# A change to a kernel

A Trainium2 kernel in raw Bass. Each change is traced through the code before it is run; then its result is given, and at the end why.

## The inputs

From the reference program:

~~~python
D_MODEL = 1024
BATCH = 1
SEQ = 256
DEPTH = 2
CHUNK = 64
HEAD_DIM = 128
MIX_WIDTH = D_MODEL
RET_WIDTH = MIX_WIDTH // 2
SB_WIDTH = MIX_WIDTH - RET_WIDTH
N_RET_HEADS = RET_WIDTH // HEAD_DIM
N_SB_HEADS = SB_WIDTH // HEAD_DIM
D_FF = ((8 * D_MODEL // 3 + 255) // 256) * 256
SB_BLOCK = 128
ROPE_BASE = 10000.0
EPS = 1e-6
IN_WIDTHS = (RET_WIDTH, RET_WIDTH, RET_WIDTH, RET_WIDTH, SB_WIDTH, SB_WIDTH, SB_WIDTH)
IN_WIDTH = sum(IN_WIDTHS)
IN_SPLITS = tuple(int(c) for c in np.cumsum(IN_WIDTHS)[:-1])
HEAD_DIM_2 = 64
ROPE_THETA = 10000.0
NEG_INF = -1e30
Q_BLOCK = 128
MLA_HEADS = 8
MLA_Q_RANK = 256
MLA_KV_RANK = 128
MLA_NOPE_DIM = 64
MLA_ROPE_DIM = 32
MLA_V_DIM = 64
DIL_PATTERNS = ((128, 1), (512, 4), (2048, 16))
DIL_HEADS_PER_GROUP = 4
DIL_HEADS = DIL_HEADS_PER_GROUP * len(DIL_PATTERNS)
BAND_BLOCK = 128
NA_HEADS = 8
NA_KH = 8
NA_KW = 16
GRID_W = 64
N_BRANCH = 3
D_FF_2 = -(-(8 * D_MODEL) // (3 * 256)) * 256
B_COLS = 3 * DIL_HEADS * HEAD_DIM_2
def setup_inputs(seed=0):
    out = dict(first_inputs(seed))
    for name, value in second_inputs(seed + 1).items():
        if name != "x":
            out[name + "_2"] = value
    return out
def setup_inputs(seed=0):
    import zlib
    import numpy as np
    out = dict(_drawn_inputs(seed))
    spreads = {}
    factors = {'ret_norm_g': 4.667,
     'sb_norm_g': 2.686,
     'g_mix_2': 8.0,
     'g_q_2': 8.0,
     'g_kv_2': 8.0,
     'rpb_2': 3.756,
     'g_ffn_2': 5.224,
     'g_final_2': 5.465}
    for name, (base, spread) in spreads.items():
        noise = np.random.default_rng([zlib.crc32(name.encode()), seed]).standard_normal(out[name].shape)
        drawn = base * np.exp(spread * noise) if base else spread * noise
        out[name] = __import__('jax').numpy.asarray(drawn.astype(out[name].dtype))
    for name, factor in factors.items():
        out[name] = (out[name] * factor).astype(out[name].dtype)
    return out
~~~

## The kernel

This version passes the check below. Parts that the changes do not touch are left out, as marked.

~~~python
from contextlib import ExitStack
import numpy as np
import concourse.bass as bass
from concourse import mybir
F32 = mybir.dt.float32
F32R = mybir.dt.float32r
BF16 = mybir.dt.bfloat16
ALU = mybir.AluOpType
ACT = mybir.ActivationFunctionType
AX = mybir.AxisListType.X
P = 128
D = 1024
SEQ = 256
NT = SEQ // P
# ... lines 15 to 18 left out
LOWEST = -3e38
# ... lines 20 to 22 left out
FFI = FF // 256
# ... lines 24 to 27 left out
A_QK = A_NOPE + A_ROPE
A_SCALE = A_QK ** -0.5
# ... lines 30 to 36 stand in the diff
TURN_ENDING = {steps[-1]: u for u, steps in enumerate(TURNS)}
TURN_AT = {{1: 2, 19: 18, 21: 20, 23: 21}.get(m, m): u for m, u in TURN_ENDING.items()}
TRANSPOSES_FIRST = [*range(8, 17), *range(18, 24)]
SCORES_AT = {15: (TURN_ENDING[17], TURN_ENDING[19]), 17: (), 18: (TURN_ENDING[21], TURN_ENDING[23]), 20: (), 21: ()}
# ... lines 41 to 46 left out
PROJ, ACC, TR = 0, 2, 6
PER_LAYER = {
# ... lines 49 to 60 left out
    "gate_low": (11, 11), "gate_ready": (11, 11), "tanh_ready": (11, 11), "up_low": (11, 11),
    "a_ready": (11, 11), "ah_ready": (11, 11), "al_ready": (11, 11), "end_ready": (1, 1), "end_high": (1, 1), "end_low": (1, 1), "diag_ready": (1, 1), "row_full": (1, 1), "row_ready": (1, 1),
# ... lines 63 to 69 stand in the diff
CREDIT = {"piece_used": RING, "x_ready": 4, "tr_free": 1, "proj_free_0": 1, "proj_free_1": 1,
          "xl_ready": 1, "o_free": 1}
BLOCK_1, BETWEEN_BLOCKS, BLOCK_2, END = range(4)
class Layer:
    def __init__(self, block, number):
        self.block, self.number = block, number
# ... lines 76 to 79 left out
class Signal:
    def __init__(self, sem, name):
        self.sem, self.name = sem, name
        self.per = PER_LAYER[name]
        self.credit = CREDIT.get(name, 0)
        self.between = BETWEEN.get(name, 0)
    def by(self, layer, n):
        one, two = self.per
        base = {
            BLOCK_1: lambda: layer.number * one,
            BETWEEN_BLOCKS: lambda: DEPTH * one,
            BLOCK_2: lambda: layer.number * two + (DEPTH * one + self.between),
            END: lambda: DEPTH * (one + two) + self.between,
        }[layer.block]()
        return self.sem, base + n + self.credit
# ... lines 95 to 99 left out
        if layer.block in (BETWEEN_BLOCKS, END):
# ... lines 101 to 111 left out
def block2_transposes():
# ... lines 113 to 120 left out
    at, where = 0, {}
    for stage, n in order:
# ... lines 123 to 126 left out
TR2 = block2_transposes()
def build(nc, weights, x_in, gains1, gains2, g_mid, g_final, consts, masks, rpb, out):
    ctx = ExitStack()
    with ctx:
        def sb(name, shape, dt=F32):
            return ctx.enter_context(nc.sbuf_tensor(name, shape, dt))
# ... lines 133 to 139 left out
        xh, xl = xhl[:, :, 0, :], xhl[:, :, 1, :]
        ah = sb("ah", [P, 3, SEQ], F32R)
        al = sb("al", [P, 3, SEQ], F32R)
        work = sb("work", [P, 6144])
        arena = sb("arena", [P, 15360])
        ident = sb("ident", [P, P])
# ... lines 146 to 152 stand in the diff
        rms_mid = sb("rms_mid", [P, NT])
        stat = sb("stat", [P, 64])
        rms = sb("rms", [P, 24])
        one_root = sb("one_root", [P, 1])
# ... lines 157 to 159 left out
        den = sb("den", [P, 40])
        rden = sb("rden", [P, 8])
        psum = ctx.enter_context(nc.psum_tensor("psum", [P, 8, 512], F32))
        def bank(n):
            return psum[:, n, :]
        def part(buf, at, *shape):
            n = int(np.prod(shape))
            v = buf[:, at:at + n]
            if len(shape) == 2:
                v = v.rearrange("p (a b) -> p a b", b=shape[1])
            if len(shape) == 4:
                v = v.rearrange("p (a b c d) -> p a b c d", b=shape[1], c=shape[2], d=shape[3])
            if len(shape) == 3:
                v = v.rearrange("p (a b c) -> p a b c", b=shape[1], c=shape[2])
            return v
# ... lines 175 to 183 left out
        stage = [part(work, 4096, NT, 512), part(work, 5120, NT, 512)]
# ... lines 185 to 192 left out
        pr0, pr1 = part(arena, 9216, 4, SEQ), part(arena, 10240, 4, P)
        d0, d1 = part(arena, 10752, 4, SEQ), part(arena, 11776, 4, P)
        rope_r = part(arena, 12288, 2, NT, 128)
        neg_tri, neg_ones = part(arena, 12800, P), part(arena, 12928, P)
# ... lines 197 to 208 stand in the diff
        biased_b = [part(arena, 3072, 512), part(work, 2048, 512)]
        prob_b = [part(arena, 12800, 512), part(work, 3072, 512)]
        prob_t_b = [part(arena, 13824, 1024), part(work, 4096, 1024)]
        biased_c = [part(arena, 3072, 1024), part(arena, 4096, 1024)]
        prob_c = [part(arena, 5120, 1024), part(arena, 6144, 1024)]
        fin = part(arena, 0, NT, D)
        y_flat = y[:, :, :].rearrange("p a b -> p (a b)")
        y_t = {"a": part(y_flat, 0, 4, SEQ), "b": part(y_flat, 1024, 2, SEQ), "c": part(y_flat, 1536, 4, SEQ)}
        S = {n: Signal(ctx.enter_context(nc.semaphore(n)), n) for n in PER_LAYER}
# ... lines 218 to 220 left out
        proj_free = [S["proj_free_0"], S["proj_free_1"]]
        acc_full, x_ready = S["acc_full"], S["x_ready"]
        tr_full, tr_free, xh_ready, xl_ready = S["tr_full"], S["tr_free"], S["xh_ready"], S["xl_ready"]
# ... lines 224 to 232 left out
        a_ready, ah_ready, al_ready = S["a_ready"], S["ah_ready"], S["al_ready"]
        diag_ready, row_full, row_ready = S["diag_ready"], S["row_full"], S["row_ready"]
        end_ready, end_high, end_low = S["end_ready"], S["end_high"], S["end_low"]
        aq_ready, ak_ready = S["aq_ready"], S["ak_ready"]
# ... lines 237 to 243 stand in the diff
        consts_loaded = ctx.enter_context(nc.semaphore("consts_loaded"))
        ident_loaded = ctx.enter_context(nc.semaphore("ident_loaded"))
# ... lines 246 to 264 left out
        dve_outside = ctx.enter_context(nc.semaphore("dve_outside"))
        select_turns = ctx.enter_context(nc.semaphore("select_turns"))
# ... lines 267 to 275 stand in the diff
            if q < DEPTH * N1:
                return Layer(BLOCK_1, q // N1), q % N1
            return Layer(BLOCK_2, (q - DEPTH * N1) // N2), (q - DEPTH * N1) % N2
# ... lines 279 to 298 left out
        def step_kind(m):
            return "abc"[m // 8], (m % 8) // 4, m % 4
        def transposed_b(m):
            return prob_t_b[1 if m in (8, 9, 14, 15) else 0]
        def transposed(m):
            kind, _, j = step_kind(m)
# ... lines 305 to 312 stand in the diff
            first = 8 * pair_in_c(u) if step_kind(TURNS[u][0])[0] == "c" else 0
            return smax[:, first + a:first + b]
        def prob_of(u):
# ... lines 316 to 321 stand in the diff
        def _(sp):
            def x_columns(a, b, loaded):
                for t in range(NT):
                    sp.dma_start(x[:, t, a:b], x_in[t * P:(t + 1) * P, a:b]).then_inc(loaded, 16)
# ... lines 326 to 329 left out
            def next_piece(q):
                n = width(*layer_of(q))
                sp.wait_ge(split_ready.sem, q - RING + 1)
                if q < 2 * RING:
                    sp.sem_inc(raw_full[q % RING].sem, 16)
                sp.dma_start(raw[:, q % RING, 0:n], weights[q][:, 0:n]).then_inc(raw_full[q % RING].sem, 16)
            def tables(some):
                for dst, src in some:
                    sp.dma_start(dst, src).then_inc(consts_loaded, 16)
            def values_by_parity(L):
                for free in proj_free:
                    sp.wait_ge(*free.by(L, 10))
# ... lines 342 to 347 stand in the diff
            quarters(1, 2)
            x_columns(512, 1024, x_rest_loaded)
# ... lines 350 to 356 left out
            for hf in range(2):
                rows = slice(hf * 64, (hf + 1) * 64)
# ... lines 359 to 363 left out
            sp.dma_start(gain2[:, :, :], gains2).then_inc(gain2_loaded, 16)
            next_piece(RING + 4)
            sp.dma_start(gain_row, g_mid.partition_broadcast(P)).then_inc(final_gain_in, 16)
            sp.dma_start(gain_mid[:, :], g_mid.rearrange("(k p) -> p k", p=P),
                         allow_slow_non_contiguous=True).then_inc(mid_gain_in, 16)
            for q in range(RING + 5, PIECES):
                L, of_layer = layer_of(q)
# ... lines 371 to 376 stand in the diff
                sp.dma_start(out[0, t * P:(t + 1) * P, n * 512:(n + 1) * 512],
                             fin[:, t, n * 512:(n + 1) * 512]).then_inc(out_stored, 16)
            sp.wait_ge(out_stored, 16 * 4)
        @block.tensor
        def _(pe):
# ... lines 382 to 389 left out
            def project(L, q, use, k0, n=512, nk=4, first=True, last=True, left=None, a=0, b=None,
                        done=True, wait=True, slot=None, between=None, left_ready=None, at=None):
# ... lines 392 to 396 left out
                for t in range(NT):
                    if first:
                        pe.wait_ge(*bank_freed(L, use, t))
                    for kk in range(nk):
                        if left_ready is not None and t == 0 and kk % 2 == 0:
                            pe.wait_ge(*xl_ready.by(L, left_ready + kk // 2 + 1))
                        mm = split_product(proj_bank(L, use, t)[:, 0:b - a], *left, k0 + kk, t,
                                           columns(nk, n, kk, a, b), slot,
                                           first and kk == 0, last and kk == nk - 1)
                        if last and kk == nk - 1 and (t == 0 or not done):
                            mm.then_inc(proj_full[t].sem, 1)
                        if between and (t, kk) == (at or (0, nk - 1)):
                            between()
                if done:
                    mm.then_inc(piece_used.sem, 1)
            def transposes(L, n, pairs):
                pe.wait_ge(*tr_free.by(L, max(0, n - 1)))
                for col, src in pairs:
                    w = src.shape[-1]
                    mm = nc.tensor.transpose(psum[0:w, TR + n % 2, col:col + P], src, ident[:, :])
                mm.then_inc(tr_full.sem, 1)
# ... lines 418 to 423 left out
            def norm1(L, groups):
                first = L.block == BLOCK_2 and L.number == 0
# ... lines 426 to 671 left out
            for layer in range(DEPTH):
# ... lines 673 to 685 left out
                pe.wait_ge(*proj_free[1].by(L, 1))
# ... lines 687 to 707 left out
                def keys_t():
# ... lines 709 to 711 left out
                    pe.wait_ge(*proj_free[1].by(L, 7))
# ... lines 713 to 715 left out
                def scores(u):
                    kind = step_kind(TURNS[u][0])[0]
                    if kind == "a":
                        for i, (step, hh) in enumerate(heads_of_turn(u)):
                            _, t, j = step_kind(step)
                            mm = nc.tensor.matmul(bank(ACC + i // 2)[:, (i % 2) * SEQ:(i % 2 + 1) * SEQ],
                                                  aq_t[0:A_QK, 2 * j + hh, t * P:(t + 1) * P],
                                                  ak_t[0:A_QK, 2 * j + hh, :], start=True, stop=True)
                    elif kind == "c":
# ... lines 725 to 732 stand in the diff
                        tq = slice(t * P, (t + 1) * P)
                        for g, at, keys in ((0, 0, slice(0, SEQ)), (1, SEQ, tq), (2, SEQ + P, tq)):
                            tile = 2 * g + j // 2
                            for hh in range(2):
                                rows = slice(64 * hh, 64 * hh + 64)
                                mm = nc.tensor.matmul(bank(ACC + hh)[:, at:at + (P if g else SEQ)],
                                                      b_t[rows, tile, tq], b_t[rows, 6 + tile, keys],
                                                      start=True, stop=True)
                    mm.then_inc(s_full.sem, 1)
# ... lines 742 to 753 stand in the diff
                    if j < 3 or last == 19:
                        return
                    pe.wait_ge(*tr_free.by(L, TR2["pt", u] + len(TURNS[u])))
                    if last == 11:
# ... lines 758 to 763 stand in the diff
                    for m in {"a": range(last - 3, last + 1), "b": (last - 2, last), "c": range(16, STEPS)}[kind]:
# ... lines 765 to 770 stand in the diff
                                for step in (m - 1, m):
                                    jj = step % 4
                                    h = 4 * g + jj
                                    mm = nc.tensor.matmul(
                                        o[64 * (jj % 2):64 * (jj % 2) + 64, (j // 2) * P:(j // 2 + 1) * P],
# ... lines 776 to 782 stand in the diff
                                    mm = nc.tensor.matmul(
                                        o[64 * hh:64 * hh + 64, j * P:(j + 1) * P], v[:, s, h * 64:(h + 1) * 64],
                                        transposed(m)[:, (2 * hh + s) * P:(2 * hh + s + 1) * P],
                                        start=s == 0, stop=s == 1)
                        if j == 3:
                            mm.then_inc(o_full.sem, 1)
# ... lines 789 to 796 left out
                def turn(m):
                    u = TURN_AT[m]
                    if m == 18:
                        pe.wait_ge(*o_free.by(L, 4))
# ... lines 801 to 805 left out
                    if m < 3:
                        pe.wait_ge(*tr_free.by(L, TR2["ak_rest"] + TURNS[u + 1][-1]))
                    if m == 7:
                        pe.wait_ge(*proj_free[1].by(L, 10))
                    if m == 15:
                        pe.wait_ge(*proj_free[1].by(L, 13))
                        pe.wait_ge(*o_free.by(L, 3))
                    for scored in SCORES_AT.get(m, (u + 1,)):
                        scores(scored)
                pe.wait_ge(*tr_free.by(L, TR2["ak"] + 1))
                pe.wait_ge(*proj_free[1].by(L, 8))
                scores(0)
                for m in range(STEPS):
                    q = 11 + m
                    between = None
                    if m == 0:
                        between = lambda: (pe.wait_ge(*proj_free[1].by(L, 8)),
# ... lines 823 to 858 left out
        def _(act):
# ... lines 860 to 1042 left out
            for layer in range(DEPTH):
# ... lines 1044 to 1058 left out
                for t in range(NT):
                    nc.scalar.activation(y[:, t, 0:256], a_tok[:, t, 0:256], ACT.Square,
                                         accum_out=stat[:, 8 + t:9 + t])
                    ins = nc.scalar.activation(y[:, t, 256:384], a_tok[:, t, 256:384], ACT.Square,
                                               accum_out=stat[:, 10 + t:11 + t])
# ... lines 1064 to 1086 left out
                def copy_t(tr, dst):
                    act.wait_ge(*tr_full.by(L, tr + 1))
                    act.wait_ge(*tr_free.by(L, tr))
                    nc.scalar.activation(dst, part(bank(TR + tr % 2), 0, 2, SEQ)[0:A_QK], ACT.Copy)\
                        .then_inc(tr_free.sem, 1)
# ... lines 1092 to 1097 left out
                for hf in range(2):
                    for t in range(NT):
                        full = used(L, 9) if (hf, t) == (1, 1) else \
                            proj_full[t].by(L, 7 + hf if t == 0 else 2)
                        src = part(proj_bank(L, 6 + hf, t), 0, 4, 128)
# ... lines 1103 to 1110 left out
                def softmax_exp(u):
                    kind, t, j = step_kind(TURNS[u][0])
                    act.wait_ge(*max_ready.by(L, u + 1))
                    if kind == "b":
                        for i in range(2):
# ... lines 1116 to 1135 stand in the diff
                split_high(L, 13)
                for m in range(STEPS):
                    q = 11 + m
                    use = (q + 6) // 2
                    if q == 11:
                        unit_out(L, 8, 11, 9, bv_tok, lambda t: rms[:, t:t + 1])
                        copy_t(TR2["ak_rest"] + 2, ak_t[0:A_QK, 6:8, :])
                    elif q == 13:
# ... lines 1144 to 1155 stand in the diff
                            act.wait_ge(*(used(L, q) if t else proj_full[0].by(L, use + 1)))
                            nc.scalar.activation(gates[:, (q - 21) // 2, t, :], bank(PROJ + t), ACT.Tanh,
# ... lines 1158 to 1173 stand in the diff
                        copy_out(L, use, 0, proj_full[0].by(L, use + 1), [(bv_tok[:, 0, 512:768], bank(PROJ)[:, 0:256])],
                                 rms[:, 0:1])
                    for u in SOFTMAX_AT.get(m, (TURN_AT[m] + 1,) if m in TURN_AT and m != 2 else ()):
                        softmax_exp(u)
                    if m == 18:
                        act.wait_ge(*used(L, 9))
                        act.wait_ge(*o_free.by(L, 4))
                        nc.scalar.activation(ah[:, 0:2, :], y_t["b"], ACT.Copy).then_inc(xh_ready.sem, 1)
                    if m == 19:
                        act.wait_ge(*used(L, 30))
                        act.wait_ge(*o_free.by(L, 2))
                        for k in (0, 2):
                            nc.scalar.activation(xh[:, k:k + 2, :], y_t["a"][:, k:k + 2, :], ACT.Copy)\
                                .then_inc(xh_ready.sem, 1)
# ... lines 1188 to 1207 left out
            for j in range(4):
                n, t = j // 2, j % 2
                cols = slice(n * 512, (n + 1) * 512)
                act.wait_ge(*x_ready.by(L, 4 + j + 1))
                ins = nc.scalar.activation(y[:, t, cols], x[:, t, cols], ACT.Square,
                                           accum_out=stat[:, 28 + j:29 + j])
# ... lines 1214 to 1225 left out
        def _(v):
# ... lines 1227 to 1299 left out
            def rotate(L, src, heads, hd, table, scale, dst, signal):
# ... lines 1301 to 1305 left out
                if rotate.last is not None:
                    v.wait_ge(*rotate.last)
# ... lines 1308 to 1310 left out
                last = nc.vector.scalar_tensor_tensor(b3[:, :, hf:hd], s3[:, :, 0:hf], scale,
                                                      tab(1, hf, hd), ALU.mult, ALU.mult)
                step.wait(L, last)
# ... lines 1314 to 1323 left out
            def rotate_unit(L, use, heads, hd, table, staged, to=None):
                for t in range(NT):
                    v.wait_ge(*proj_free[t].by(L, use + 1))
# ... lines 1327 to 1329 left out
            def copy_t(L, tr, dst, rows=P, others=False):
                v.wait_ge(*tr_full.by(L, tr + 1))
                if others:
                    v.wait_ge(*tr_free.by(L, tr))
                n = dst.free_size() if callable(dst.free_size) else dst.free_size
                src = psum[0:rows, TR + tr % 2, 0:n]
                if len(dst.shape) == 3:
                    src = src.rearrange("p (a b) -> p a b", b=dst.shape[2])
                nc.vector.tensor_copy(dst, src).then_inc(tr_free.sem, 1)
            def copy_by_parity(L, tr, k, others=False):
                v.wait_ge(*tr_full.by(L, tr + 1))
                if others:
# ... lines 1342 to 1347 stand in the diff
                    v.wait_ge(*waits[j - first])
                    xs = x[:, t, n * 512:(n + 1) * 512]
                    if scaled:
                        ins = nc.vector.scalar_tensor_tensor(xs, bank(ACC + j), rms[:, 6 + t:7 + t], xs,
# ... lines 1352 to 1355 left out
            def ffn(L, F, U, after):
                def activate(i):
                    v.wait_ge(*gate_low.by(L, i + 1))
                    nc.vector.tensor_tensor(mlp_gate, halves(gate_banks(i))[0], mlp_gate, ALU.add)\
                        .then_inc(proj_free[0].sem, 1)
                    v.wait_ge(*proj_free[0].by(L, U + i + 1))
# ... lines 1362 to 1367 left out
                    nc.vector.tensor_tensor(mlp_up, halves(up_banks(i))[0], mlp_up, ALU.add)\
                        .then_inc(proj_free[1].sem, 1)
                    v.wait_ge(*proj_free[1].by(L, U + i + 1))
# ... lines 1371 to 1393 left out
                nc.vector.tensor_copy(rms_row, bank(ACC)[:, 0:SEQ]).then_inc(row_ready.sem, 1)
# ... lines 1395 to 1569 left out
            for layer in range(DEPTH):
# ... lines 1571 to 1627 left out
                v.wait_ge(*proj_free[1].by(L, 5))
# ... lines 1629 to 1637 left out
                v.wait_ge(*rotate.last)
# ... lines 1639 to 1642 left out
                step.wait(L, nc.vector.tensor_tensor(keys, cos_k, sin_k, ALU.add))
# ... lines 1644 to 1656 left out
                def row_max(u):
                    kind, t, j = step_kind(TURNS[u][0])
                    v.wait_ge(*s_full.by(L, u + 1))
# ... lines 1660 to 1667 left out
                        return
                    n = 2 * len(TURNS[u])
# ... lines 1670 to 1683 stand in the diff
                        step.wait(L, nc.vector.tensor_reduce(smax[:, 4:4 + n], src, AX, ALU.max))
                    nc.vector.tensor_scalar(smax_of(u, 0, n), smax_of(u, 4, 4 + n), -A_SCALE if kind == "a" else -1.0,
                                            None, ALU.mult).then_inc(max_ready.sem, 1)
# ... lines 1687 to 1697 stand in the diff
                def output(i):
# ... lines 1699 to 1713 stand in the diff
                        g = gates[:, 2 * branch + n, t, :]
                        nc.vector.scalar_tensor_tensor(g, g, 1.0, bank(PROJ + t), ALU.add, ALU.mult)\
                            .then_inc(proj_free[t].sem, 1)
                        if between and t == 0:
                            between()
                def merge_sum(use, branch, n):
                    v.wait_ge(*proj_free[1].by(L, use + 1))
                    v.wait_ge(*sum_ready.by(L, n + 1))
                    nc.vector.tensor_tensor(gates[:, n, :, :], gates[:, n, :, :],
                                            gates[:, 2 * branch + n, :, :], ALU.add)\
                        .then_inc(merged_ready.sem, 1)
                row_max(0)
                unit_sums(0)
                for m in range(STEPS):
                    q = 11 + m
                    u = TURN_AT.get(m)
                    def probs_out():
                        if step_kind(m)[0] == "b":
                            for i in range(2):
# ... lines 1733 to 1739 stand in the diff
                            output(5)
                        merge(q, (35 - q) // 2, (q - 32) % 2, 20 + q - 32,
# ... lines 1742 to 1764 left out
                    if m in (5, 7):
                        first = 0 if m == 5 else 4
# ... lines 1767 to 1774 stand in the diff
                        unit_sums(TURN_ENDING[19])
                        split_low(L, 31)
                    elif m == 18:
# ... lines 1778 to 1811 left out
            for j, full in enumerate((acc_full.by(L, 3), acc_full.by(L, 4), acc_full.by(L, 5),
                                      used(L, FFN2 + 32))):
                n, t = j // 2, j % 2
                cols = slice(n * 512, (n + 1) * 512)
# ... lines 1816 to 1821 left out
            step.wait(L, nc.vector.tensor_scalar(stat[:, 0:2], stat[:, 28:30], 1.0 / D, EPS, ALU.mult, ALU.add))
# ... lines 1823 to 1833 left out
        def _(pool):
# ... lines 1835 to 1844 left out
                                                pattern=[[0, s.shape[1]], [1, s.shape[2]]],
                                                channel_multiplier=-1).then_inc(signal.sem, 1)
# ... lines 1847 to 1858 stand in the diff
                    if n == 0:
                        pool.wait_ge(*xl_ready.by(L, 11))
                    else:
                        pool.wait_ge(*merged_ready.by(L, 1))
                    nc.gpsimd.tensor_tensor(gates[:, n, :, :], gates[:, n, :, :], gates[:, 2 + n, :, :],
                                            ALU.add).then_inc(sum_ready.sem, 1)
# ... lines 1865 to 1881 left out
    both = np.concatenate([gate[k0 * P:(k0 + 4) * P, c], up[k0 * P:(k0 + 4) * P, c]], axis=1)
# ... lines 1883 to 1919 left out
    both = np.stack([np.concatenate([c, c], 1), np.concatenate([-s, s], 1)])
    return np.ascontiguousarray(both.reshape(2, NT, P, dim).transpose(2, 0, 1, 3).astype(np.float32))
def _tables():
# ... lines 1923 to 1925 left out
    for h in range(4):
        log_g = np.log1p(-np.exp2(-5.0 - h))
        seen = key // CHUNK <= query // CHUNK
        decay[h] = np.where(seen, np.exp(log_g * np.abs(query - key)), 0.0) * HD ** -0.5
    decay = decay.astype(np.float32)
    band = np.where(np.abs(key - query) <= 64, 0.0, NEG)
    masks = [band[0:P], band[P:SEQ]] + [np.where(key % d == query % d, 0.0, NEG)[0:P] for d in (4, 16)]
    c, cc = np.arange(GRID_W)[:, None], np.arange(GRID_W)[None, :]
    start = np.clip(c - 8, 0, GRID_W - 16)
    cols = np.where((cc >= start) & (cc < start + 16), 0.0, NEG)
    p = np.arange(P)
    tables = {
        "ident": np.eye(P), "rope_b": _rope(64), "rope_a": _rope(A_ROPE), "rope_r": _rope(HD),
        "decay0": decay[:, 0:P, :].transpose(1, 0, 2), "decay1": decay[:, P:SEQ, P:SEQ].transpose(1, 0, 2),
        "neg_tri": np.where(p[:, None] >= p[None, :], -1.0, 0.0), "neg_ones": -np.ones((P, P)),
        "col_mask": np.concatenate([cols, cols])[:, ::-1],
    }
    masks = np.concatenate(masks, axis=1)
    return {k: np.ascontiguousarray(t.astype(np.float32)) for k, t in tables.items()}, masks.astype(np.float32)
def kernel(**inputs):
# ... lines 1946 to 1964 left out
~~~

## The check

Each version is built for the chip and then run in the instruction-level simulator with its race detector on. The run must end, and the outputs must be finite and agree with the reference within bounds. A version can fail by a data race, a semaphore race, a deadlock, NaN or inf, wrong values, a read of memory that it has not written, or a refusal by the build. The simulator fills memory that was never written with NaN and refuses most reads of bytes that still belong to an earlier tile.

## Change 1, to the kernel above

~~~diff
--- before.py
+++ after.py
@@ -30,7 +30,10 @@
 A_COLS = 256 + 128 + A_ROPE
 C_SCALE = 64 ** -0.5
 GRID_W = 64
-BIAS_RUN = 5 * 31 + GRID_W
+GRID_H = SEQ // GRID_W
+SEEN_W = 40
+SEEN = SEEN_W * GRID_H
+BIAS_RUN = (GRID_H - 1) * 31 + SEEN_W + 8
 STEPS = 24
 TURNS = [(0,), (1,), (2, 3), (4, 5), (6, 7), (8, 9), (10, 11), (12, 13), (14, 15)] + \
     [(16, 17), (18, 19), (20, 21), (22, 23)]
@@ -63,7 +66,7 @@
     "aq_ready": (0, 1), "ak_ready": (0, 1), "bv_in": (0, 64),
     "s_full": (0, len(TURNS)), "max_ready": (0, len(TURNS)), "p_ready": (0, len(TURNS)),
     "unit_ready": (0, len(TURNS)),
-    "o_full": (0, 6), "o_free": (0, 6), "bias_in": (0, 32), "bias_ready": (0, 1), "merged_ready": (0, 2), "sum_ready": (0, 2),
+    "o_full": (0, 6), "o_free": (0, 6), "bias_in": (0, 64), "cv_in": (0, 16 * 40), "bias_ready": (0, 1), "merged_ready": (0, 2), "sum_ready": (0, 2),
     "dve_step": (26, 52), "act_step": (6, 0),
 }
 BETWEEN = {"x_ready": 4, "sumsq_ready": 1, "var_ready": 1, "root_ready": 1, "rms_ready": 1}
@@ -146,7 +149,7 @@
         mask_b = sb("mask_b", [P, 1024], BF16)
         rope_b = sb("rope_b", [P, 2, NT, 64])[:, :, :, :]
         rope_a = sb("rope_a", [P, 2, NT, A_ROPE])[:, :, :, :]
-        col_mask = sb("col_mask", [P, GRID_W])
+        col_mask = sb("col_mask", [P, NT, SEEN_W])[:, :, :]
         gain1 = sb("gain1", [P, DEPTH, 24])
         gain2 = sb("gain2", [P, DEPTH, 19])
         gain_mid = sb("gain_mid", [P, KT])
@@ -197,12 +200,14 @@
         tmp_a, tmp_b = part(arena, 14336, 512), part(arena, 14848, 512)
         aq_t, ak_t = part(arena, 0, 8, SEQ), part(arena, 2048, 8, SEQ)
         av = part(arena, 4096, NT, 512)
-        bias = part(arena, 0, 8, 6 * GRID_W)
+        bias = part(arena, 0, 8, NT, SEEN)
+        cv_rest = part(arena, 2560, NT, 2, 64)
         bias_runs = part(work, 0, 8, BIAS_RUN)
         b_t = part(arena, 5120, 12, SEQ)
         bv = part(arena, 8192, NT, 768)
         c_t = part(arena, 9728, 8, SEQ)
         cv = part(arena, 11776, NT, 512)
+        cv_tok = stage[1]
         prob = part(arena, 12800, 1024)
         prob_t4 = [xf[:, 0, :], xf[:, 1, :], part(arena, 13824, 512), part(arena, 14592, 512)]
         bv_tok = part(arena, 9728, NT, 768)
@@ -237,7 +242,7 @@
         s_full, max_ready, p_ready = S["s_full"], S["max_ready"], S["p_ready"]
         unit_ready, bv_in = S["unit_ready"], S["bv_in"]
         o_full, o_free = S["o_full"], S["o_free"]
-        bias_in, bias_ready, merged_ready = S["bias_in"], S["bias_ready"], S["merged_ready"]
+        bias_in, bias_ready, merged_ready, cv_in = S["bias_in"], S["bias_ready"], S["merged_ready"], S["cv_in"]
         sum_ready = S["sum_ready"]
         x_rest_loaded = ctx.enter_context(nc.semaphore("x_rest_loaded"))
         x_loaded = [ctx.enter_context(nc.semaphore(f"x_loaded_{i}")) for i in range(2)]
@@ -267,9 +272,12 @@
         block = ctx.enter_context(nc.Block())
         def quarter(buf, i):
             return buf[:, i // 4, (i % 4) * 512:(i % 4 + 1) * 512]
+        cols = consts["col_mask"]
+        seen_masks = bass.AP(cols.tensor, cols.offset + GRID_W - SEEN_W,
+                             [[GRID_W, 32], [32 * GRID_W - 24, NT], [1, SEEN_W]])
         loads = [(rope_r, consts["rope_r"]), (neg_tri, consts["neg_tri"]), (neg_ones, consts["neg_ones"]),
                  (d0, consts["decay0"]), (d1, consts["decay1"]),
-                 (rope_b, consts["rope_b"]), (rope_a, consts["rope_a"]), (col_mask[:, :], consts["col_mask"])]
+                 (rope_b, consts["rope_b"]), (rope_a, consts["rope_a"]), *((col_mask[r:P:GRID_H, :, :], seen_masks) for r in range(GRID_H))]
         def width(L, q):
             return NARROW.get(q, PIECE) if L.block == BLOCK_2 else PIECE
         def layer_of(q):
@@ -305,8 +313,20 @@
             if kind == "b":
                 return transposed_b(m)[:, (j % 2) * 512:(j % 2 + 1) * 512]
             return part(arena, 7168 + 512 * j, 512) if m >= 20 else prob_t4[j]
+        def heads_c(buf, u):
+            return part(buf[pair_in_c(u)], 0, 4, SEEN)
+        def rest_c(u):
+            return part(prob_c[pair_in_c(u)], 4 * SEEN, P)
         def o_bank(kind, t):
             return bank(ACC + 3 if kind == "b" else ACC + 2 + t)
+        def o_c(j, t):
+            at = (j // 2) * SEQ + t * P
+            return bank(ACC + 2 + j % 2)[:, at:at + P]
+        def out_c(t):
+            return [bank(ACC + 2 + a).rearrange("p (k t c r) -> p k t c r", k=2, t=NT, r=GRID_H)[:, :, t, :, :]
+                    for a in range(2)]
+        def y_c(t):
+            return [by_column(y_t["c"][:, a::2, :])[:, :, t * 32:(t + 1) * 32, :] for a in range(2)]
         def pair_in_c(u):
             return step_kind(TURNS[u][0])[2] // 2
         def smax_of(u, a, b):
@@ -316,6 +336,10 @@
             return prob_c[pair_in_c(u)] if step_kind(TURNS[u][0])[0] == "c" else prob
         def heads_of_turn(u):
             return [(step, hh) for step in TURNS[u] for hh in range(2)]
+        def by_column(tokens):
+            return tokens.rearrange("p k (r c) -> p k c r", r=GRID_H)
+        def of_tile(tokens, t):
+            return tokens.rearrange("p k (r c) -> p k r c", r=GRID_H)[:, :, :, t * 32:(t + 1) * 32]
         def by_parity(tokens):
             return tokens.rearrange("p k (i s) -> p k s i", s=2)
         @block.sync
@@ -342,6 +366,16 @@
                 for s in range(2):
                     for t in range(NT):
                         sp.dma_start(bv[t * 64:(t + 1) * 64, s, :], bv_tok[s:P:2, t, :]).then_inc(bv_in.sem, 16)
+            def values_by_column(L, t, r):
+                for free in proj_free:
+                    sp.wait_ge(*free.by(L, 13))
+                sp.wait_ge(*s_full.by(L, TURN_ENDING[7] + 1))
+                at = (r % 2) * GRID_W + 24 * t
+                sp.dma_start(cv[r:P:GRID_H, t, :], cv_tok[at:at + 32, r // 2, :]).then_inc(cv_in.sem, 16)
+                for i in range(4):
+                    sp.dma_start(cv_rest[32 * i + r:32 * i + 32:GRID_H, t, :, :],
+                                 cv_tok[at + 32:at + SEEN_W, r // 2, :]
+                                 .rearrange("p (a i e) -> p a i e", a=2, i=4)[:, :, i, :]).then_inc(cv_in.sem, 16)
             x_columns(0, 256, x_loaded[0])
             quarters(0)
             x_columns(256, 512, x_loaded[1])
@@ -371,6 +405,8 @@
                 if L.block == BLOCK_2 and of_layer == 18:
                     values_by_parity(L)
                 next_piece(q)
+                if L.block == BLOCK_2 and 25 <= of_layer < 33:
+                    values_by_column(L, (of_layer - 25) // GRID_H, (of_layer - 25) % GRID_H)
             for j in range(3):
                 t, n = j // 2, j % 2
                 sp.wait_ge(out_ready, j + 1)
@@ -725,8 +761,9 @@
                         for i, (step, hh) in enumerate(heads_of_turn(u)):
                             _, t, j = step_kind(step)
                             rows = slice(64 * hh, 64 * hh + 64)
-                            mm = nc.tensor.matmul(bank(ACC + 2 * pair_in_c(u) + hh)[:, (i // 2) * SEQ:(i // 2 + 1) * SEQ],
-                                                  c_t[rows, j, t * P:(t + 1) * P], c_t[rows, 4 + j, :],
+                            mm = nc.tensor.matmul(bank(ACC + 2 * pair_in_c(u) + hh)[:, (i // 2) * SEQ:(i // 2) * SEQ + SEEN],
+                                                  c_t[rows, j, t * P:(t + 1) * P],
+                                                  c_t[rows, 4 + j, t * 96:t * 96 + SEEN],
                                                   start=True, stop=True)
                     else:
                         _, t, j = step_kind(TURNS[u][0])
@@ -742,12 +779,25 @@
                 def probs_t(u):
                     n = TR2["pt", u]
                     pe.wait_ge(*unit_ready.by(L, u + 1))
+                    if step_kind(TURNS[u][0])[0] == "c":
+                        heads = heads_c(prob_c, u)
+                        transposes(L, n, [(i * P, heads[:, i, 0:P]) for i in range(4)])
+                        transposes(L, n + 1, [(0, rest_c(u))])
+                        return
                     if step_kind(TURNS[u][0])[0] == "b":
                         blocks = [p[:, b * P:(b + 1) * P] for p in prob_b for b in range(4)]
                     else:
                         blocks = [prob_of(u)[:, b * P:(b + 1) * P] for b in range(4 * len(TURNS[u]))]
                     for i in range(len(blocks) // 4):
                         transposes(L, n + i, [(b * P, blocks[4 * i + b]) for b in range(4)])
+                def rest_values(t, first):
+                    for j in range(4):
+                        rest = transposed(first + j - j % 2 + 1)
+                        for hh in range(2):
+                            rows = slice(64 * (j % 2) + 32 * hh, 64 * (j % 2) + 32 * hh + 32)
+                            mm = nc.tensor.matmul(o_c(j, t)[64 * hh:64 * hh + 64], cv_rest[rows, t, j // 2, :],
+                                                  rest[rows, 0:P], start=False, stop=True, skip_group_check=True)
+                    return mm
                 def weighted(u):
                     last = TURNS[u][-1]
                     kind, t, j = step_kind(last)
@@ -758,6 +808,8 @@
                         pe.wait_ge(*bv_in.by(L, 64))
                     if last == 15:
                         pe.wait_ge(*max_ready.by(L, TURN_ENDING[19] + 1))
+                    if last == 23:
+                        pe.wait_ge(*cv_in.by(L, 16 * 40))
                     if last == 3:
                         for free in proj_free:
                             pe.wait_ge(*free.by(L, 9))
@@ -765,6 +817,17 @@
                         kind, t, j = step_kind(m)
                         if j == (1 if kind == "b" else 0):
                             pe.wait_ge(*o_free.by(L, max(0, m // 4 - (0 if kind == "b" else 1))))
+                        if kind == "c":
+                            main = transposed(m - j % 2)
+                            for hh in range(2):
+                                h, i = 2 * j + hh, 2 * (j % 2) + hh
+                                nc.tensor.matmul(o_c(j, t)[64 * hh:64 * hh + 64], cv[:, t, h * 64:(h + 1) * 64],
+                                                 main[:, i * P:(i + 1) * P], start=t == 0 and j < 2, stop=False,
+                                                 skip_group_check=True)
+                            if j == 3:
+                                mm = rest_values(t, m - 3)
+                                mm.then_inc(o_full.sem, 1)
+                            continue
                         o = o_bank(kind, t)
                         if kind == "b":
                             for b, (g, s) in enumerate(((0, 0), (0, 1), (1, t), (2, t))):
@@ -776,7 +839,7 @@
                                         bv[:, s, h * 64:(h + 1) * 64], transposed(step)[:, b * P:(b + 1) * P],
                                         start=b == 0, stop=b == 3)
                         else:
-                            v = av if kind == "a" else cv
+                            v = av
                             for s in range(2):
                                 for hh in range(2):
                                     h = 2 * j + hh
@@ -1116,20 +1179,25 @@
                             ins = nc.scalar.activation(
                                 prob_b[i], biased_b[i], ACT.Exp, bias=smax[:, i:i + 1],
                                 accum_out=den[:, 32 + 4 * t + j + i:33 + 4 * t + j + i])
+                    elif kind == "c":
+                        for i in range(4):
+                            at = 16 + 8 * t + 2 * j + i
+                            ins = nc.scalar.activation(
+                                heads_c(prob_c, u)[:, i, :], heads_c(biased_c, u)[:, i, :], ACT.Exp,
+                                bias=smax_of(u, i, i + 1), accum_out=den[:, at:at + 1])
                     else:
-                        at = (0 if kind == "a" else 16) + 8 * t + 2 * j
+                        at = 8 * t + 2 * j
                         for i in range(2 * len(TURNS[u])):
-                            src = bank(ACC + i // 2)[:, (i % 2) * SEQ:(i % 2 + 1) * SEQ] if kind == "a" else \
-                                biased_c[pair_in_c(u)][:, i * SEQ:(i + 1) * SEQ]
+                            src = bank(ACC + i // 2)[:, (i % 2) * SEQ:(i % 2 + 1) * SEQ]
                             ins = nc.scalar.activation(
-                                prob_of(u)[:, i * SEQ:(i + 1) * SEQ], src, ACT.Exp, bias=smax_of(u, i, i + 1),
-                                scale=A_SCALE if kind == "a" else 1.0, accum_out=den[:, at + i:at + i + 1])
+                                prob[:, i * SEQ:(i + 1) * SEQ], src, ACT.Exp, bias=smax_of(u, i, i + 1),
+                                scale=A_SCALE, accum_out=den[:, at + i:at + i + 1])
                     ins.then_inc(p_ready.sem, 1)
                 def branch_c_high(t):
                     act.wait_ge(*used(L, 31))
                     act.wait_ge(*o_free.by(L, 5 + t))
-                    tq = slice(t * P, (t + 1) * P)
-                    nc.scalar.activation(xh[:, 4:8, tq], y_t["c"][:, :, tq], ACT.Copy).then_inc(xh_ready.sem, 1)
+                    nc.scalar.activation(of_tile(xh[:, 4:8, :], t), of_tile(y_t["c"], t), ACT.Copy)\
+                        .then_inc(xh_ready.sem, 1)
                 softmax_exp(0)
                 for b in (1, 2):
                     copy_t(TR2["ak_rest"] + b - 1, ak_t[0:A_QK, 2 * b:2 * b + 2, :])
@@ -1144,12 +1212,14 @@
                         copy_out(L, use, 1, used(L, q), [(bv_tok[:, 1, 512:768], bank(PROJ + 1)[:, 0:256])],
                                  rms[:, 1:2])
                     elif q in (15, 17, 19):
-                        dst = {15: stage[1], 17: stage[0], 19: cv}[q]
+                        dst = {15: stage[1], 17: stage[0], 19: cv_tok}[q]
                         at = 4 if q == 15 else 0
                         unit_out(L, use, q, use + 1, dst, lambda t: rms[:, at + t:at + t + 1])
                     elif q < 32 and q % 2 == 1:
                         if q == 21:
                             act.wait_ge(*bias_ready.by(L, 1))
+                        if q == 31:
+                            act.wait_ge(*cv_in.by(L, 16 * 40))
                         if q == 25:
                             act.wait_ge(*p_ready.by(L, TURN_ENDING[15] + 1))
                         for t in range(NT):
@@ -1158,16 +1228,17 @@
                                                  scale=rms[:, 6 + t:7 + t]).then_inc(proj_free[t].sem, 1)
                     if m == 1:
                         act.wait_ge(*tr_full.by(L, TR2["ak_rest"] + 3))
-                        for r in range(2):
-                            src = bass.AP(rpb.tensor, layer * (8 * 465) + ((5 - r) * 31 - 48),
-                                          [[1, GRID_W], [465, 8], [1, BIAS_RUN]])
-                            act.dma_start(bias_runs[r * 64:(r + 1) * 64, :, :], src).then_inc(bias_in.sem, 16)
+                        for r in range(GRID_H):
+                            src = bass.AP(rpb.tensor, layer * (8 * 465) + ((7 - r) * 31 - 24),
+                                          [[1, 32], [465, 8], [1, BIAS_RUN]])
+                            act.dma_start(bias_runs[r:P:GRID_H, :, :], src).then_inc(bias_in.sem, 16)
                     if m == 2:
                         softmax_exp(TURN_AT[m] + 1)
                     if m == STEPS - 1:
-                        act.wait_ge(*o_full.by(L, 5))
-                        nc.scalar.activation(y_t["c"][:, :, 0:P], part(bank(ACC + 2), 0, 4, P), ACT.Copy, scale=0.5)\
-                            .then_inc(o_free.sem, 1)
+                        act.wait_ge(*o_full.by(L, 6))
+                        for to, src in zip(y_c(0), out_c(0)):
+                            ins = nc.scalar.activation(to, src, ACT.Copy, scale=0.5)
+                        ins.then_inc(o_free.sem, 1)
                         branch_c_high(0)
                     split_high(L, q + 3)
                     if q == 12:
@@ -1342,6 +1413,10 @@
                     v.wait_ge(*tr_free.by(L, tr))
                 nc.vector.tensor_copy(b_t[:, k:k + 2, :].rearrange("p k (s i) -> p k s i", s=2),
                                       by_parity(part(bank(TR + tr % 2), 0, 2, SEQ))).then_inc(tr_free.sem, 1)
+            def copy_by_column(L, tr, k):
+                v.wait_ge(*tr_full.by(L, tr + 1))
+                nc.vector.tensor_copy(c_t[:, k:k + 2, :].rearrange("p k (c r) -> p k c r", r=GRID_H),
+                                      by_column(part(bank(TR + tr % 2), 0, 2, SEQ))).then_inc(tr_free.sem, 1)
             def add_to_x(L, waits, first=0, scaled=False):
                 for j in range(first, first + len(waits)):
                     n, t = j // 2, j % 2
@@ -1670,14 +1745,12 @@
                     if kind == "c":
                         if u == TURN_ENDING[15] + 1:
                             v.wait_ge(*bias_ready.by(L, 1))
-                        at = 2 * GRID_W if t == 0 else 0
                         for i, (m, hh) in enumerate(heads_of_turn(u)):
                             j = step_kind(m)[2]
-                            rev = part(bias[:, 2 * j + hh, :], at, 4, GRID_W)[:, :, ::-1]
-                            two = part(psum[:, ACC + 2 * pair_in_c(u) + hh, :], (i // 2) * SEQ, 4, GRID_W)
+                            scored = psum[:, ACC + 2 * pair_in_c(u) + hh, (i // 2) * SEQ:(i // 2) * SEQ + SEEN]
                             ins = nc.vector.tensor_tensor_reduce(
-                                part(biased_c[pair_in_c(u)], i * SEQ, 4, GRID_W), two, rev, 1.0, LOWEST, ALU.add, ALU.max,
-                                smax_of(u, 4 + i, 5 + i))
+                                heads_c(biased_c, u)[:, i, :], scored, bias[:, 2 * j + hh, t, :], 1.0, LOWEST,
+                                ALU.add, ALU.max, smax_of(u, 4 + i, 5 + i))
                         step.wait(L, ins)
                     else:
                         src = psum[:, ACC:ACC + 2, :].rearrange("p a (b s) -> p (a b) s", s=SEQ)[:, 0:n, :]
@@ -1687,11 +1760,14 @@
                 def unit_sums(u):
                     kind, t, j = step_kind(TURNS[u][0])
                     v.wait_ge(*p_ready.by(L, u + 1))
-                    heads = prob_b if kind == "b" else \
-                        [prob_of(u)[:, i * SEQ:(i + 1) * SEQ] for i in range(2 * len(TURNS[u]))]
+                    heads = {"a": [prob[:, i * SEQ:(i + 1) * SEQ] for i in range(2 * len(TURNS[u]))], "b": prob_b,
+                             "c": [heads_c(prob_c, u)[:, i, 0:P] for i in range(4)]}[kind]
                     at = 32 + 4 * t + j if kind == "b" else (0 if kind == "a" else 16) + 8 * t + 2 * j
                     first = 4 * pair_in_c(u) if kind == "c" else 0
                     step.wait(L, nc.vector.reciprocal(rden[:, first:first + len(heads)], den[:, at:at + len(heads)]))
+                    if kind == "c":
+                        nc.vector.tensor_tensor(part(rest_c(u), 0, 4, 32), heads_c(prob_c, u)[:, :, P:SEEN],
+                                                rden[:, first:first + 4].unsqueeze(2).to_broadcast([P, 4, 32]), ALU.mult)
                     for hh, p in enumerate(heads, first):
                         ins = nc.vector.tensor_scalar(p, p, rden[:, hh:hh + 1], None, ALU.mult)
                     ins.then_inc(unit_ready.sem, 1)
@@ -1699,15 +1775,19 @@
                     kind, t = "abc"[i // 2], i % 2
                     k = 2 if kind == "b" else 4
                     v.wait_ge(*o_full.by(L, i + 1))
-                    to = by_parity(y_t["b"])[:, :, t, :] if kind == "b" else y_t[kind][:, :, t * P:(t + 1) * P]
-                    nc.vector.tensor_scalar(to, part(o_bank(kind, t), 0, k, P), 0.5, None, ALU.mult)\
-                        .then_inc(o_free.sem, 1)
+                    if kind == "c":
+                        pairs = zip(y_c(t), out_c(t))
+                    else:
+                        to = by_parity(y_t["b"])[:, :, t, :] if kind == "b" else y_t[kind][:, :, t * P:(t + 1) * P]
+                        pairs = [(to, part(o_bank(kind, t), 0, k, P))]
+                    for to, src in pairs:
+                        ins = nc.vector.tensor_scalar(to, src, 0.5, None, ALU.mult)
+                    ins.then_inc(o_free.sem, 1)
                 def branch_low(n, src, high, low):
                     v.wait_ge(*xh_ready.by(L, n + 1))
                     nc.vector.tensor_tensor(low, src, high.bitcast(F32), ALU.subtract).then_inc(xl_ready.sem, 1)
                 def branch_c_low(t):
-                    tq = slice(t * P, (t + 1) * P)
-                    branch_low(9 + t, y_t["c"][:, :, tq], xh[:, 4:8, tq], xl[:, 4:8, tq])
+                    branch_low(9 + t, of_tile(y_t["c"], t), of_tile(xh[:, 4:8, :], t), of_tile(xl[:, 4:8, :], t))
                 def merge(q, branch, n, at_full, between=None):
                     for t in range(NT):
                         v.wait_ge(*(used(L, q) if t else proj_full[0].by(L, at_full)))
@@ -1733,7 +1813,8 @@
                                 copy_t(L, TR2["pt", u] + i, transposed_b(m)[:, i * 512:(i + 1) * 512])
                             return
                         for i, of in enumerate(TURNS[u]):
-                            copy_t(L, TR2["pt", u] + i, transposed(of), others=u == 0)
+                            copy_t(L, TR2["pt", u] + i,
+                                   transposed(of)[:, 0:P] if of >= 16 and i else transposed(of), others=u == 0)
                     if q >= 32:
                         if m == STEPS - 1:
                             v.wait_ge(*o_free.by(L, 5))
@@ -1767,8 +1848,7 @@
                         if m == 5:
                             v.wait_ge(*bv_in.by(L, 64))
                         for b in range(2):
-                            copy_t(L, TR2["cq" if m == 5 else "ck"] + b,
-                                   c_t[:, first + 2 * b:first + 2 * b + 2, :])
+                            copy_by_column(L, TR2["cq" if m == 5 else "ck"] + b, first + 2 * b)
                     if m < 18 and m != 1:
                         split_low(L, q + 2)
                     if m == 17:
@@ -1847,12 +1927,15 @@
             for layer in range(DEPTH):
                 L = Layer(BLOCK_2, layer)
                 pool.wait_ge(*s_full.by(L, TURN_ENDING[7] + 1))
-                pool.wait_ge(*bias_in.by(L, 32))
+                pool.wait_ge(*bias_in.by(L, 64))
                 for h in range(8):
                     run = bias_runs[:, h, :]
-                    windows = bass.AP(run.tensor, run.offset, [run.ap[0], [31, 6], [1, GRID_W]])
-                    ins = nc.gpsimd.tensor_tensor(part(bias[:, h, :], 0, 6, GRID_W), windows,
-                                                  col_mask[:, :].unsqueeze(1).to_broadcast([P, 6, GRID_W]), ALU.add)
+                    for t in range(NT):
+                        windows = bass.AP(run.tensor, run.offset + 8 * t + SEEN_W - 1,
+                                          [run.ap[0], [-1, SEEN_W], [31, GRID_H]])
+                        ins = nc.gpsimd.tensor_tensor(part(bias[:, h, t, :], 0, SEEN_W, GRID_H), windows,
+                                                      col_mask[:, t, ::-1].unsqueeze(2).to_broadcast([P, SEEN_W, GRID_H]),
+                                                      ALU.add)
                 ins.then_inc(bias_ready.sem, 1)
                 for n in range(2):
                     pool.wait_ge(*proj_free[1].by(L, 22 + n))
~~~

### Trace

1. Hunks in order.
- Constants: `GRID_H = 4`, `SEEN_W = 40`, `SEEN = 160`, `BIAS_RUN = 3*31+48 = 141` (was 219).
- `bias_in` 32→64; new `cv_in` 640.
- `col_mask` becomes [P,2,40], loaded by four strided DMAs.
- `bias` takes arena 0–2560, `cv_rest` 2560–2816; `cv_tok = stage[1]` (work 5120–6144).
- Helpers for views: `heads_c`, `rest_c`, `o_c`, `out_c`, `y_c`, `by_column`, `of_tile`.
- SP: `values_by_column`, called for of_layer 25–32.
- PE: c scores over 160 keys, a four-head transpose plus one "rest" transpose, and c outputs in banks ACC+2 and ACC+3 by parity of j.
- ACT: c exp, `cv_tok` at q 19, a `cv_in` wait at q 31, four bias DMAs, t=0 output after `o_full` 6.
- DVE: `copy_by_column`, c row max, `unit_sums`, `output`, `branch_c_low`, `probs_out`.
- Pool: bias windows in column order.

2. Does a 40-column window hold every key? `start = clip(c-8, 0, 48)`, 16 wide. For c 0..31 the columns are 0..39; for c 32..63 they are 24..63. Token position is 4c+r, so keys begin at 24·4 = 96, as in `t * 96:t * 96 + SEEN`; t=1 ends at 256. The grid has four rows, and the earlier bias also covered all four. Complete.

3. Mask. The table row is reversed: entry k is column 63−k. `seen_masks` starts at 24; t=0 reads entry 24+k, column 39−k; t=1 adds 2048−24, giving row 32+p, column 63−k. `col_mask[:, t, ::-1]` then yields columns k' and 24+k'. Partition 4p+r holds query column p of row r. The values match. `loads` grows from 8 to 11 entries; the wait on `consts_loaded` is in left-out lines and cannot be read.

4. Bias. DRAM index = (7−r)·31 − 24 + p + run index; run index = 8t + 39 − k' + 31·kr. The sum is (7−r+kr)·31 + 15 + p + 8t − k', and p+8t−k' equals query column minus key column. The old form gave (5−r+a)·31 − 48 + c + 63 − kc, the same quantity. Run index peaks at 8+39+93 = 140 < 141. DRAM spans 100 at least (r=3) up to 3720+3255+193+31+140 = 7339, below 2·3720. Four DMAs of 16 give the awaited 64.

5. Is `cv_tok` overwritten or overwriting too soon? At q 15 `stage[1]` held the c queries; ACT rewrites it at q 19. DVE at m=5 runs `copy_by_column` on the "cq" transposes before `split_low(L, 18)` in the same trip, so PE must have done those transposes before it can use piece 18, and q 19's `proj_full` follows. The Trainium skill's TensorE page states that matmuls start and end in program order. That WAR is ordered.

6. The DMAs read `cv_tok` after `proj_free` 13 on both banks: use (19+6)//2 = 12, thus count 13. `unit_out`'s body is left out. Who rewrites work 5120–6144 next? `gates` is not printed; the q 21 and q 25 waits fit it lying over `work`, where index 5 at q 31 would be 5120–6144, and there `act.wait_ge(*cv_in.by(L, 16 * 40))` stands. `prob_t_b[1]` stops at 5120.

7. Count and deadlock. Eight calls of 1+4 DMAs are 40, times 16 = 640. The wait takes the full count, so no partial landing can satisfy it. Can ACT at q 31 stop SP from issuing of_layer 32? `next_piece` needs piece 32−RING split; before q 31 ACT has done `split_high` through piece 33. SP blocked at of_layer 25 waits for q 19, which needs no piece beyond about 22. No cycle is seen; RING itself is left out.

8. Destinations. `cv_rest` and `bias` lie over `aq_t`/`ak_t`; `s_full` of `TURN_ENDING[7] + 1` = 5 covers all five a-score turns. `cv` 11776–12800 starts where `c_t` ends. Partitions: `cv[r:P:4]` receives 32 columns from (r%2)·64+24t; maximum row 64+24+40 = 128. `cv_rest[32i+r:32i+32:4]` is eight rows, for all i, r, t: fully written.

9. Does the rest product pair the right heads? `rest_c` packs head i into columns 32i..32i+31, so after the transpose partition 32i + 4c''+r. `rows = 64*(j%2)+32*hh` equals 32i; `cv_rest[..., j // 2, :]` is head 4(j//2)+i = 2j+hh. `transposed(first + j - j % 2 + 1)` is step 17 or 19 (21 or 23), where `probs_out` put the second copy with `[:, 0:P]`. Main is step 16 or 18. The two transposes still spend two `tr_free` counts. All agree. Sizes: 640+128 = 768 ≤ 1024.

10. PSUM accumulation. `start=t == 0 and j < 2` fires on j=0 (ACC+2) and j=1 (ACC+3), once for each half of the partitions. Later column ranges find clear bits and overwrite; the rest products add. t=1 has no start, yet its columns 128–255 and 384–511 were cleared by t=0. This is the idiom given by the Trainium skill's PSUM page.

11. Different row tiles in one bank? In `rest_values` bank ACC+2, partitions 0–63, gets only rows 0–31 (j=0, 2), partitions 64–127 only rows 32–63; ACC+3 likewise rows 64 and 96. No bank × quadrant sees two 32-row tiles. Row start 96 is a legal tile position on the TensorE page.

12. t=0 now writes ACC+3 while the wait at m=16 is only `o_free` 3; is b's output 3 still there? `if m == 18: pe.wait_ge(*o_free.by(L, 4))` precedes this on PE. Pair-1 scores in those banks are consumed by row max before the probabilities exist.

13. Evacuation: both tiles share both banks, so ACT reading t=0 could meet PE writing t=1, or DVE reading t=1. ACT waits `o_full` 6; DVE waits `o_free` 5 before `output(5)`, and the count is on ACT's second read. PE at m=20 wants only `o_free` 4, so ACT's later wait makes no cycle.

14. Views. `out_c` and `y_c` are both [P,2,32,4], with j = a+2k. `of_tile` gives [P,4,4,32], three free dimensions; tile 0 and tile 1 touch disjoint runs. `unit_sums` multiplies columns 128–159 into `rest_c` after `step.wait` on the reciprocal, and the final scale carries `unit_ready`. Row max has one PSUM input. Pool's operands are all SBUF.

15. Weighing: no fault follows from the printed lines. The riskiest new access is the two-bank c output, read by ACT and DVE; `act.wait_ge(*o_full.by(L, 6))` with `v.wait_ge(*o_free.by(L, 5))` closes it. What remains open is the unseen `consts_loaded` count and builder strictness on the new patterns. The forecast is a pass.

Verdict before the run: it passes the check (chance of passing: 77 in 100).

### Result

The version passed the check. It also gave the right result on a Trainium2 chip.

## Why change 1 passed

A near version failed with a data race:

~~~text
PsumBankConflict: PSUM bank conflict (core 0): PE WRITE(psum) and the earlier PE WRITE(psum) both use PSUM bank 4, partitions 0-31, and nothing orders them: the earlier instruction is PE instruction #4136 and engine PE is only synchronized with PE instructions through #4121. PSUM collision: two Tensor Engine matmuls from different row tiles (stationary operands at SBUF partitions 0 and 64, tiling mode 32x64) write the same PSUM bank quadrant (partitions 0-63 and 0-63) without ordering. The PE array runs different row tiles of one tiling mode concurrently; on trn2 this is NRT error 1004 (PSUM_COLLISION) at 4 or more fp32 columns per matmul and silently wrong sums at 1-2 columns.
[cut]
~~~

From that version to this one (the hunks that bear on the fault; 7 others are left out):

~~~diff
--- before.py
+++ after.py
@@ -317,4 +320,12 @@
         def o_bank(kind, t):
             return bank(ACC + 3 if kind == "b" else ACC + 2 + t)
+        def o_c(j, t):
+            at = (j // 2) * SEQ + t * P
+            return bank(ACC + 2 + j % 2)[:, at:at + P]
+        def out_c(t):
+            return [bank(ACC + 2 + a).rearrange("p (k t c r) -> p k t c r", k=2, t=NT, r=GRID_H)[:, :, t, :, :]
+                    for a in range(2)]
+        def y_c(t):
+            return [by_column(y_t["c"][:, a::2, :])[:, :, t * 32:(t + 1) * 32, :] for a in range(2)]
         def pair_in_c(u):
             return step_kind(TURNS[u][0])[2] // 2
@@ -783,4 +791,12 @@
                     for i in range(len(blocks) // 4):
                         transposes(L, n + i, [(b * P, blocks[4 * i + b]) for b in range(4)])
+                def rest_values(t, first):
+                    for j in range(4):
+                        rest = transposed(first + j - j % 2 + 1)
+                        for hh in range(2):
+                            rows = slice(64 * (j % 2) + 32 * hh, 64 * (j % 2) + 32 * hh + 32)
+                            mm = nc.tensor.matmul(o_c(j, t)[64 * hh:64 * hh + 64], cv_rest[rows, t, j // 2, :],
+                                                  rest[rows, 0:P], start=False, stop=True, skip_group_check=True)
+                    return mm
                 def weighted(u):
                     last = TURNS[u][-1]
@@ -802,4 +818,15 @@
                         if j == (1 if kind == "b" else 0):
                             pe.wait_ge(*o_free.by(L, max(0, m // 4 - (0 if kind == "b" else 1))))
+                        if kind == "c":
+                            main = transposed(m - j % 2)
+                            for hh in range(2):
+                                h, i = 2 * j + hh, 2 * (j % 2) + hh
+                                nc.tensor.matmul(o_c(j, t)[64 * hh:64 * hh + 64], cv[:, t, h * 64:(h + 1) * 64],
+                                                 main[:, i * P:(i + 1) * P], start=t == 0 and j < 2, stop=False,
+                                                 skip_group_check=True)
+                            if j == 3:
+                                mm = rest_values(t, m - 3)
+                                mm.then_inc(o_full.sem, 1)
+                            continue
                         o = o_bank(kind, t)
                         if kind == "b":
@@ -812,16 +839,4 @@
                                         bv[:, s, h * 64:(h + 1) * 64], transposed(step)[:, b * P:(b + 1) * P],
                                         start=b == 0, stop=b == 3)
-                        elif kind == "c":
-                            main, rest = transposed(m - j % 2), transposed(m - j % 2 + 1)
-                            for hh in range(2):
-                                h, i = 2 * j + hh, 2 * (j % 2) + hh
-                                nc.tensor.matmul(o[64 * hh:64 * hh + 64, j * P:(j + 1) * P],
-                                                 cv[:, t, h * 64:(h + 1) * 64], main[:, i * P:(i + 1) * P],
-                                                 start=True, stop=False)
-                            for hh in range(2):
-                                rows = slice(64 * (j % 2) + 32 * hh, 64 * (j % 2) + 32 * hh + 32)
-                                mm = nc.tensor.matmul(o[64 * hh:64 * hh + 64, j * P:(j + 1) * P],
-                                                      cv_rest[rows, t, j // 2, :], rest[rows, 0:P],
-                                                      start=False, stop=True)
                         else:
                             v = av
@@ -1219,7 +1236,8 @@
                         softmax_exp(TURN_AT[m] + 1)
                     if m == STEPS - 1:
-                        act.wait_ge(*o_full.by(L, 5))
-                        nc.scalar.activation(by_column(y_t["c"])[:, :, 0:32, :], part(bank(ACC + 2), 0, 4, 32, GRID_H),
-                                             ACT.Copy, scale=0.5).then_inc(o_free.sem, 1)
+                        act.wait_ge(*o_full.by(L, 6))
+                        for to, src in zip(y_c(0), out_c(0)):
+                            ins = nc.scalar.activation(to, src, ACT.Copy, scale=0.5)
+                        ins.then_inc(o_free.sem, 1)
                         branch_c_high(0)
                     split_high(L, q + 3)
@@ -1758,10 +1776,12 @@
                     k = 2 if kind == "b" else 4
                     v.wait_ge(*o_full.by(L, i + 1))
-                    src = part(o_bank(kind, t), 0, k, P)
                     if kind == "c":
-                        to, src = by_column(y_t["c"])[:, :, t * 32:(t + 1) * 32, :], part(o_bank(kind, t), 0, 4, 32, GRID_H)
+                        pairs = zip(y_c(t), out_c(t))
                     else:
                         to = by_parity(y_t["b"])[:, :, t, :] if kind == "b" else y_t[kind][:, :, t * P:(t + 1) * P]
-                    nc.vector.tensor_scalar(to, src, 0.5, None, ALU.mult).then_inc(o_free.sem, 1)
+                        pairs = [(to, part(o_bank(kind, t), 0, k, P))]
+                    for to, src in pairs:
+                        ins = nc.vector.tensor_scalar(to, src, 0.5, None, ALU.mult)
+                    ins.then_inc(o_free.sem, 1)
                 def branch_low(n, src, high, low):
                     v.wait_ge(*xh_ready.by(L, n + 1))
~~~

The place most easily broken is the remainder product of branch c. With `rows = slice(64 * (j % 2) + 32 * hh, ...)` the 32-row stationary operand starts at partition 0, 32, 64 or 96, so each start is a different row tile.

The near version sent every j of a tile to one bank through `o[64 * hh:64 * hh + 64, j * P:(j + 1) * P]`. There j even and j odd, at the same hh, used row tiles 0 and 64 (or 32 and 96) on the same 64 output partitions. The message fits: bank 4 is ACC + 2, the operands start at 0 and 64, the mode is 32x64, the partitions are 0-63. By the `rows` formula, starts 0 and 64 are an hh = 0 product of an even and of an odd j; the message does not give j itself.

The deciding rule comes from the message and the Trainium skill's PSUM page: different row tiles must not write one bank and quadrant at the same time, and software must keep them apart.

Here `bank(ACC + 2 + j % 2)` keeps them apart. Bank 4 sees row tile 0 on partitions 0-63 and 32 on 64-127; bank 5 sees 64 and 96. The remainder products now come after all four j of a tile, so a `start` on j = 2 or 3 would clear the written bits of j = 0 or 1 before their remainder is added; `start=t == 0 and j < 2` avoids that. Both tiles share both banks, so `act.wait_ge(*o_full.by(L, 6))` holds the first read until both are written.

The trace in hindsight. The forecast was right. Step 11 decided it: it listed the row tiles per bank and partition half and found one in each, which is the very property the near version lacked. Steps 10 and 13 closed the start flags and the evacuation order that the shared banks need.

No step's conclusion is false here. Step 2 is loose by one column: for c 0..31 the keys end at column 38, and the window's column 39 is masked. The recounts hold: 640 for `cv_in`, run index 140 below 141, DRAM maximum 7339 below 7440, five a-score turns.

Step 6 guessed where `gates` lies, and step 7 left RING open. Step 3 left open the `consts_loaded` count for 11 loads. The run ended with right values in the simulator and on the chip, so neither that count nor the builder's view of the new patterns stopped it.

To carry over. When matmuls with fewer than 128 contraction rows start at different SBUF partitions, tabulate row tile against PSUM bank and output quadrant; two row tiles of one tiling mode in one cell must be kept apart, as by a separate bank, another quadrant or an ordering.
